# A change to a kernel

A Trainium2 kernel in raw Bass. Each change is traced through the code before it is run; then its result is given, and at the end why.

## The inputs

From the reference program:

~~~python
D_MODEL = 2048
BATCH = 1
SEQ = 256
DEPTH = 1
HEAD_DIM = 128
D_MIX = D_MODEL
POOL_WIDTH = D_MIX // 4
N_POOL_GROUPS = 4
POOL_GROUP_DIM = POOL_WIDTH // N_POOL_GROUPS
POOL_WINDOWS = (2, 4, 8, 16)
ATTN_WIDTH = D_MIX // 2
N_ATTN_HEADS = ATTN_WIDTH // HEAD_DIM
LRU_WIDTH = D_MIX - POOL_WIDTH - ATTN_WIDTH
N_LRU_BLOCKS = 4
LRU_BLOCK_DIM = LRU_WIDTH // N_LRU_BLOCKS
LRU_CONV_WIDTH = 4
LRU_C = 8.0
D_FF = ((8 * D_MODEL // 3 + 255) // 256) * 256
FFN_CONV_WIDTH = 3
Q_BLOCK = 128
N_IN = POOL_WIDTH + 3 * ATTN_WIDTH + N_ATTN_HEADS + 2 * LRU_WIDTH
EPS = 1e-6
DEPTH_2 = 2
CHUNK = 64
N_MEM = 256
N_BRANCH = 4
BRANCH_WIDTH = D_MODEL // 4
N_HEADS = BRANCH_WIDTH // HEAD_DIM
IDX_HEADS = 8
IDX_DIM = 64
TOPK_MAX = 256
ROPE_BASE = 10000.0
W = BRANCH_WIDTH
SPLIT_SIZES = (W, W, W, W, IDX_HEADS * IDX_DIM, IDX_DIM, IDX_HEADS,
               W, W, W, W,
               W, W, W, W,
               W, W,
               N_BRANCH * D_MODEL)
def setup_inputs(seed=0):
    out = dict(first_inputs(seed))
    for name, value in second_inputs(seed + 1).items():
        if name != "x":
            out[name + "_2"] = value
    return out
def setup_inputs(seed=0):
    import zlib
    import numpy as np
    out = dict(_drawn_inputs(seed))
    spreads = {}
    factors = {'lru_conv_b': 4.928,
     'lru_ba': 23.192,
     'lru_bi': 8.0,
     'ffn_conv_b': 7.256,
     'qk_norm_g_2': 8.0,
     'ret_norm_g_2': 5.935,
     'hgrn_norm_g_2': 5.833}
    for name, (base, spread) in spreads.items():
        noise = np.random.default_rng([zlib.crc32(name.encode()), seed]).standard_normal(out[name].shape)
        drawn = base * np.exp(spread * noise) if base else spread * noise
        out[name] = jnp.asarray(drawn.astype(out[name].dtype))
    for name, factor in factors.items():
        out[name] = (out[name] * factor).astype(out[name].dtype)
    return out
~~~

## The kernel

This version passes the check below. Parts that the changes do not touch are left out, as marked.

~~~python
import itertools
from contextlib import ExitStack
import numpy as np
import concourse.bass as bass
from concourse import mybir
F32 = mybir.dt.float32
F32R = mybir.dt.float32r
ALU = mybir.AluOpType
ACT = mybir.ActivationFunctionType
AX = mybir.AxisListType
P = 128
S = 256
TB = S // P
D = 2048
KD = D // P
NW = 512
NB = D // NW
KC = 2
GT = KD // KC
RING = 4
HD = 128
NH = 4
FF = 5632
NFF = FF // NW
ADA = 6 * D
AH = D // 2
X_HOME = 19
X_FROM, X_TO, X_LEFT = 14, 32, 56
# ... lines 29 to 41 stand in the diff
FAR = -1.0e30
POOL_WINDOWS = (2, 4, 8, 16)
SCALE = float(HD) ** -0.5
FRONT = ("mk0", "mk1", "mv0", "y", "p", "q0", "x", "k0", "v0", "q1", "k1", "v1", "o0", "o1", "o2", "o3", "mv1",
# ... lines 46 to 58 left out
G_FF = FRONT.index("g0")
F_TILES += [(u, j) for u in range(F_OUT + 2, G_FF) for j in range(GT)]
F_TILES += [(G_FF + i, j) for j in range(GT) for i in range(2)]
F_END = [max(t for t, (v, _) in enumerate(F_TILES) if v == u) + 1 for u in range(len(FRONT))]
# ... lines 63 to 68 left out
BLOCKS = [q * KD + 2 * s + c for s in range(GT) for q in (1, 0) for c in range(2)]
M_GATE1 = len(BLOCKS)
BLOCKS += [2 * KD + k for k in range(KD)]
M_FF = len(BLOCKS)
# ... lines 73 to 76 left out
def ada_slots(n):
    if n < X_FROM:
        first = (14, 16, 4, 6)[n % 4]
    elif n < X_TO:
        first = (X_HOME, X_HOME + 2, 4, 6, 14, 16)[(n - X_FROM) % 6]
    elif n < X_LEFT:
        first = (X_HOME, X_HOME + 2, 14, 16)[(n - X_TO) % 4]
# ... lines 84 to 99 left out
        self.kind, self.branch, self.n, self.first, self.tiles = kind, branch, n, first, tiles
        self.acts, self.dves = acts, dves
        self.end = first + tiles
SECTIONS = ((4, 0, 1, 2, 3), (0, 1, 2, 3), (0, 2, 1, 3), (0, 1))
# ... lines 104 to 120 left out
USES = layer_uses()
# ... lines 122 to 125 left out
T_A, T_B, T_C, T_M, T_OUT = (next(use.first for use in USES if use.branch == b) for b in range(5))
# ... lines 127 to 151 left out
class Steps:
    def __init__(self, eng, sem):
        self.eng, self.sem, self.base, self.count, self.outer = eng, sem, 0, 0, []
# ... lines 155 to 159 left out
    def enter(self, index, per):
        self.outer.append((self.base, self.count))
        self.base = self.base + self.count + index * per
        self.count = 0
    def leave(self, trips, per):
        assert self.count == per, (self.count, per)
        base, count = self.outer.pop()
        self.base, self.count = base, count + trips * per
def build(nc, t):
    with ExitStack() as ctx:
        def sb(name, shape, dt=F32):
            return ctx.enter_context(nc.sbuf_tensor(name, shape, dt))
        def sem(name):
            return ctx.enter_context(nc.semaphore(name))
        x = sb("x_rows", [P, TB, D])
        hT_hi = sb("hT_hi", [P, KD, S], F32R)
        hT_lo = sb("hT_lo", [P, KD, S], F32R)
# ... lines 177 to 180 left out
        R = sb("R", [P, 19456])
# ... lines 182 to 192 left out
        mod = sb("mod", [P, ADA // P])
        sc = sb("sc", [P, 336])
        pg = [ctx.enter_context(nc.psum_tensor(f"pg{b}", [P, TB, NW], F32)) for b in range(2)]
        pm_all = ctx.enter_context(nc.psum_tensor("pm", [P, 4, NW], F32))
        pm = [pm_all[:, b, :] for b in range(4)]
        def view(kb, *dims):
            n = int(np.prod(dims))
            assert int(kb * 256) + n <= 19456
            v = R[:, int(kb * 256):int(kb * 256) + n]
            names = "abcd"[:len(dims)]
            if len(dims) == 1:
                return v
            return v.rearrange(f"p ({' '.join(names)}) -> p {' '.join(names)}",
                               **{k: d for k, d in zip(names[1:], dims[1:])})
# ... lines 207 to 212 left out
        def flat(v):
            names = "abcd"[:len(v.shape) - 1]
            return v.rearrange(f"p {' '.join(names)} -> p ({' '.join(names)})")
        def V(name):
            return vec[:, VEC[name][0]:VEC[name][1]]
        def LV(name):
            return lvec[:, LVEC[name][0]:LVEC[name][1]]
# ... lines 220 to 226 stand in the diff
        sin = C("sin").rearrange("p (a d) -> p a d", a=TB)
        ssq = sc[:, 16:18]
# ... lines 229 to 270 left out
        X_, Y_, GR, GI, A_, TH = [slot(i, 4, S) for i in (1, 3, 4, 5, 6, 7)]
# ... lines 272 to 278 left out
        y_pool, y_b0, y_lru = slot(8, 4, S), slot(11, 4, S), slot(3, 4, S)
# ... lines 280 to 283 left out
        hf_2 = slot(4, KD, S)
# ... lines 285 to 310 left out
        g_cv = view(32, 4, S)
        a_f = view(36, 4, S)
# ... lines 313 to 317 left out
        U = view(0, 5, TB, NW)
# ... lines 319 to 334 left out
        rows_b = view(28, 2, TB, NW)
        rope_t = view(16, TB, NW)
        PT_b = view(28, NH, TB, S)
        T = [view(0, NH, S), view(16, NH, S), view(20, NH, S), view(24, NH, S)]
        spans = (view(10, NH * S // 4), view(8, NH * S // 2))
# ... lines 340 to 345 stand in the diff
            sem, ("vec_in", "con_in", "late_in", "cons1_in", "mem1_in", "band_in", "fw_in", "lw_in"))
        x_in = [sem(f"x_in{tb}") for tb in range(TB)]
        mem_in = [sem(f"mem_in{i}") for i in range(4)]
        ada_in = {i: sem(f"ada_in{i}") for i in sorted({load[0] for n in range(len(BLOCKS)) for load in ada_loads(n)})}
        raw_in = [sem(f"raw_in{i}") for i in range(RING)]
        ffn_ada_in = {i: sem(f"ffn_ada_in{i}") for i in range(14, 19)}
        front_in = [sem(f"front_in{i}") for i in range(RAW_DEEP)]
        out_stored, out_half, last_ready = map(sem, ("out_stored", "out_half", "last_ready"))
        hi_done, lo_done, tile_used = map(sem, ("hi_done", "lo_done", "tile_used"))
        evac_act, evac_dve = map(sem, ("evac_act", "evac_dve"))
        dve_step, act_step = map(sem, ("dve_step", "act_step"))
# ... lines 357 to 361 left out
        hT_hi_done, hm_ready, xr_ready = map(sem, ("hT_hi_done", "hm_ready", "xr_ready"))
        ssq_done, var_done, std_done = map(sem, ("ssq_done", "var_done", "std_done"))
        rows_ready, rowsT_ps, hf_done, hT_ready = map(sem, ("rows_ready", "rowsT_ps", "hf_done", "hT_ready"))
        hss_done, hstd_done, hn_ready, mem_ss, spl_done = map(
            sem, ("hss_done", "hstd_done", "hn_ready", "mem_ss", "spl_done"))
        T_ps, T_sb = map(sem, ("T_ps", "T_sb"))
        logit_ps, max_done, exp_done, P_T_ps, P_T_sb, o_ps = map(
            sem, ("logit_ps", "max_done", "exp_done", "P_T_ps", "P_T_sb", "o_ps"))
        silu_done, y_ready, y_T_ps, y_T_sb, y_split = map(
            sem, ("silu_done", "y_ready", "y_T_ps", "y_T_sb", "y_split"))
        gate_sb, gate_out, gate_in, F_split = map(sem, ("gate_sb", "gate_out", "gate_in", "F_split"))
        lam_in, lam_out = map(sem, ("lam_in", "lam_out"))
        zf_ps, zf_in, zf_out, F_ready, F_ps, F_sb, wf_hi_done, wf_ready = map(
            sem, ("zf_ps", "zf_in", "zf_out", "F_ready", "F_ps", "F_sb", "wf_hi_done", "wf_ready"))
        pool_ps, pool_sb = map(sem, ("pool_ps", "pool_sb"))
        lru_ps, lru_act, lru_dve = map(sem, ("lru_ps", "lru_act", "lru_dve"))
        ff_ps, ff_tap, ff_conv, ff_silu, aT_ready = map(
            sem, ("ff_ps", "ff_tap", "ff_conv", "ff_silu", "aT_ready"))
# ... lines 380 to 386 stand in the diff
            sem, ("xb_ready", "xT_ps", "xT_hi_done", "hk_ready", "rs_ready", "fg_in", "x_normed"))
        sw_hi_done, sw_ready, smallT_sb = map(sem, ("sw_hi_done", "sw_ready", "smallT_sb"))
# ... lines 389 to 394 left out
        P_MEM0, P_MIX, P_Y, P_MEM1, P_FF = 0, 4, 12, 20, 28
        FRONT_SSQ = TB + TB * NB
        LATE = ((52, 3, 5), (57, 5, 8), (65, 7, 9), (74, 3, 11), (85, 17, 28), (113, 1, 1), (117, 2, 3), (120, 4, 9), (134, 6, 12))
        WEIGH_FEEDS = [8, 8, 11, 11, 11, 13, 15, 17, 20, 20, 22, 23, 26, 26, 27, 30, 31, 32, 33, 35, 37, 37, 38, 40,
# ... lines 399 to 402 left out
        SCALED = 6
# ... lines 404 to 420 left out
        X_TURN = turn_after(WEIGH_FEEDS[X_LEFT - 1])
        def front_bank(u, tb=slice(None)):
# ... lines 423 to 426 left out
        def _(sp):
            def tile(g):
# ... lines 429 to 436 stand in the diff
                if g == 0:
# ... lines 438 to 441 left out
                for n in CHUNK_TURNS.get(g, ()):
                    if n == X_FROM:
                        sp.wait_ge(rowsT_ps, GT)
                    if ada_before(n) is not None:
                        sp.wait_ge(ada_used, ada_before(n) + 1)
                    for at, first, last in ada_loads(n):
                        sp.dma_start(half_slots(at, (last - first) // AH).rearrange("p a d -> p (a d)"),
                                     t["w_ada"][n][:, first:last]).then_inc(ada_in[at], 16)
                if g in (5, 6):
                    rows(g - 5)
# ... lines 452 to 458 stand in the diff
                if g == 58:
                    sp.dma_start(con1, t["con1"]).then_inc(cons1_in, 16)
                    sp.dma_start(pool_w, t["pool_w"]).then_inc(cons1_in, 16)
                if g in (112, 114, 116, 118):
                    p = (g - 112) // 2
                    sp.wait_ge(y_ready, 2)
                    sp.dma_start(mem_f1[:, 4 * p:4 * p + 4, :], t["mem_T"][:, 4 * p:4 * p + 4, :]).then_inc(mem1_in, 16)
            def tiles(group, count=GT):
                for g in range(count):
                    sp.wait_ge(lo_done, group * GT + g - RING + 1)
# ... lines 469 to 510 left out
        def _(act):
# ... lines 512 to 533 left out
            def y_transposed(occ, dest, gain=None):
                for q in range(2):
                    act.wait_ge(y_T_ps, occ * 2 + q + 1)
                    for c in range(2):
                        k = 2 * q + c
                        i = act.activation(dest[:, k, :], pm[2 + q][:, c * S:(c + 1) * S], ACT.Copy,
                                           scale=1.0 if gain is None else gain[:, k:k + 1])
                    i.then_inc(y_T_sb, 1)
# ... lines 542 to 559 left out
            def refill(p, src):
                act.activation(flat(hT_hi[:, 2 * p:2 * p + 2, :]), flat(src), ACT.Copy).then_inc(hT_hi_done, 1)
            def refill_at(g):
# ... lines 563 to 576 left out
                p, late = divmod(g - F_END[G_FF - 1], 2)
# ... lines 578 to 585 left out
            def upto(t):
                nonlocal fed
                while fed < t:
                    g = fed
                    act.wait_ge(front_in[RAW_PLACE[g]] if g < FT else raw_in[g % RING], 16 * (RAW_TURN[g] if g < FT else 1))
                    if g >= RING:
                        act.wait_ge(tile_used, g - RING + 1)
                    act.activation(w_hi[:, g % RING, :, :].rearrange("p c n -> p (c n)"), raw_at(g),
                                   ACT.Copy).then_inc(hi_done, 1)
                    u = front_takes.get(g)
                    if u is not None:
                        act.wait_ge(tile_used, F_END[u])
                        name = FRONT[u]
                        if name == "x":
                            for b in range(4):
                                i = act.activation(X_[:, b, :], front_bank(u)[:, b // 2, b % 2 * S:(b % 2 + 1) * S],
                                                   ACT.Identity, bias=V("conv_b")[:, b:b + 1],
                                                   scale=V("conv_w")[:, 4 * b + 3:4 * b + 4])
                            i.then_inc(evac_act, 1)
                        else:
                            act.activation(flat(front_dest[name]), flat(front_bank(u)), ACT.Copy,
                                           scale=SCALE if name in ("q0", "q1") else 1.0).then_inc(evac_act, 1)
                    for l in range(LAYERS):
                        tb = g - F_END[FRONT.index(f"mk{l}")] - RING
                        if 0 <= tb < TB:
                            mem_head_squares(l, tb)
                    refill_at(g)
                    fed += 1
            def modulated(p, rows, first):
                n = first + 4 * p
                for c in range(2):
                    k = 2 * p + c
                    act.activation(hT_hi[:, k, :], rows[:, k, :], ACT.Identity, bias=mod[:, n + 2 + c:n + 3 + c],
                                   scale=mod[:, n + c:n + c + 1])
                for c in range(2):
                    k = 2 * p + c
# ... lines 622 to 638 stand in the diff
                    act.wait_ge(max_done, occ * NH + h + 1)
                    for tb in range(TB):
                        i = act.activation(S_[:, h, tb, :], S_[:, h, tb, :], ACT.Exp,
                                           bias=nmax[:, 2 * h + tb:2 * h + tb + 1],
                                           accum_out=psum_of[:, 2 * h + tb:2 * h + tb + 1])
                    i.then_inc(exp_done, 1)
                def probs(h):
                    act.wait_ge(P_T_ps, occ * NH + h + 1)
                    act.activation(flat(PT[h]), pm[h][:, :], ACT.Copy).then_inc(P_T_sb, 1)
# ... lines 648 to 749 left out
            for q in range(2):
                act.wait_ge(pool_ps, q + 1)
                act.activation(flat(pool_d[:, 2 * q:2 * q + 2, :]), pm[2 + q][:, :],
                               ACT.Copy).then_inc(pool_sb, 1)
# ... lines 754 to 760 left out
            gate(0, GR, "ba")
            upto(68)
            for q in range(2):
# ... lines 764 to 771 stand in the diff
            act.wait_ge(lru_act, 1)
            act.wait_ge(F_ready, 1)
            act.wait_ge(spl_done, 1)
            for b in range(4):
                i = act.activation(A_[:, b, :], GR[:, b, :], ACT.Exp, scale=spl[:, b:b + 1])
# ... lines 777 to 783 left out
            act.activation(flat(F_t), pm[2][:, 0:TB * 8], ACT.Copy, scale=-1.0).then_inc(F_sb, 1)
            act.wait_ge(lru_act, 4)
            act.activation(flat(GR), flat(Y_), ACT.Square).then_inc(lru_act, 1)
            upto(73)
            act.wait_ge(lru_act, 5)
            act.activation(flat(GR), flat(GR), ACT.Identity, bias=1.0, scale=0.044715).then_inc(lru_act, 1)
            upto(75)
            act.wait_ge(lru_dve, 2)
            act.activation(flat(TH), flat(TH), ACT.Sqrt).then_inc(lru_act, 1)
            act.wait_ge(lru_dve, 3)
# ... lines 794 to 807 stand in the diff
                    act.activation(sq_2[n % 2][:, tb, :], x[:, tb, n * NW:(n + 1) * NW], ACT.Square,
# ... lines 809 to 813 left out
            act.activation(rstd, ssq, ACT.Sqrt).then_inc(std_done, 1)
# ... lines 815 to 821 stand in the diff
            def tap(j):
                for q in range(2):
                    act.wait_ge(ff_ps, j * 4 + q + 1)
                    for c in range(2):
                        k = 2 * q + c
                        i = act.activation(g_cv[:, k, :], pm[q][:, c * S:(c + 1) * S], ACT.Identity,
                                           bias=ff_col("ffn_b", j, k, 1), scale=ff_col("ffn_w", j, k, 3, 2))
# ... lines 829 to 863 left out
            def entry(l, n):
                act.wait_ge(xT_ps, l * NB + n + 1)
                gain = gain_0 if l == 0 else LV("norm_g")
                for c in range(4):
                    k = 4 * n + c
                    i = act.activation(hT_hi[:, k, :], pm[n % 2 * 2 + c // 2][:, c % 2 * S:(c % 2 + 1) * S], ACT.Copy,
                                       scale=gain[:, k:k + 1])
# ... lines 871 to 880 left out
            for l in range(LAYERS):
# ... lines 882 to 904 left out
                def upto(t):
                    nonlocal fed
                    while fed < t:
                        if l < LAYERS - 1 or fed < LTILES:
                            split((tile0 + fed) // GT, (fed % GT,))
                        use = TAKES.get(fed)
                        fed += 1
                        if use is not None:
                            take_use(use)
# ... lines 914 to 969 left out
                for tb in range(TB):
                    i = act.activation(small_u[:, tb, :], pm[1][:, tb * SMALL:(tb + 1) * SMALL], ACT.Copy,
                                       scale=rs[:, tb:tb + 1])
# ... lines 973 to 979 left out
                for h in range(IDX_HEADS):
                    upto(T_A + 22 + h // 2)
                    act.wait_ge(rel_ps, l * IDX_HEADS + h + 1)
                    act.activation(flat(rel[:, h, :, :]), pm[h % 4][:, :], ACT.Relu,
                                   scale=float(IDX_DIM) ** -0.5).then_inc(rel_sb, 1)
# ... lines 985 to 1005 left out
                y_transposed(2 + l * 4 + 1, br_f, gain=LV("ret_g"))
                upto(T_C + 14)
                for q in range(2):
                    act.wait_ge(T_ps, tb0 + 8 + q + 1)
# ... lines 1010 to 1015 stand in the diff
                upto(T_C + 46)
                head_std(HN0 + l * HN + 2, 8)
                upto(T_C + 52)
                y_transposed(2 + l * 4 + 2, br_f, gain=LV("hgrn_g"))
# ... lines 1020 to 1044 left out
        def _(pe):
# ... lines 1046 to 1085 left out
            def rows_T(q, rows):
                for c in range(KC):
                    k = q * KC + c
                    for tb in range(TB):
                        i = pe.transpose(pm[q % 2][:, c * S + tb * P:c * S + (tb + 1) * P],
                                         rows[:, tb, k * P:(k + 1) * P], ident)
                i.then_inc(rowsT_ps, 1)
# ... lines 1093 to 1116 left out
            def upto(t):
                nonlocal done
                while done < t:
                    u, j = F_TILES[done]
                    before = BEFORE[u]
                    if j == 0 and before is not None:
                        if FRONT[before].startswith("o"):
                            pe.wait_ge(evac_dve, V_OUT + before - F_OUT + 1)
                        else:
                            pe.wait_ge(evac_act, F_ACTS[before])
                        if FRONT[before] == "x":
                            pe.wait_ge(lru_dve, 1)
                    if j == 0 and FRONT[u] == "p":
                        pe.wait_ge(T_sb, 2)
                    if j == 0 and FRONT[u] == "q0":
                        pe.wait_ge(T_sb, 4)
                    if j == 0 and FRONT[u] == "o3":
                        pe.wait_ge(y_ready, 2)
                    if FRONT[u] == "mk0" and j % 2 == 0:
                        pe.wait_ge(hT_ready, P_MEM0 + j // 2 + 1)
                    if FRONT[u] in ("y", "o0", "mv1", "g0"):
                        pe.wait_ge(hT_ready, {"y": P_MIX, "o0": P_Y, "mv1": P_MEM1, "g0": P_FF}[FRONT[u]] + j + 1)
                    pe.wait_ge(lo_done, done + 1)
                    for c in range(KC):
                        k = j * KC + c
                        if FRONT[u] in COLUMNS:
                            for b in range(4):
                                i = column_passes(front_bank(u)[:, b // 2, b % 2 * S:(b % 2 + 1) * S], k, done % RING, c, b)
                        else:
                            for tb in range(TB):
                                i = passes(front_bank(u, tb), hT, k, tb, done % RING, c, k == 0, k == KD - 1)
                    i.then_inc(tile_used, 1)
                    done += 1
# ... lines 1150 to 1340 left out
            for l in range(LAYERS):
# ... lines 1342 to 1465 left out
                for h in range(NH):
                    pe.matmul(pm[h][:, 0:S], QK2[:, 1, h, 0:P], QK2[:, 0, h, :], start=True, stop=True)
# ... lines 1468 to 1474 stand in the diff
                y_T(2 + l * 4 + 1, U[:, 0, :, :])
                upto(T_C + 10)
                pe.wait_ge(evac_act, evac0 + 18)
                transposes(U[:, 0, :, :], (0, 1), T_ps)
                upto(T_C + 18)
                pe.wait_ge(evac_act, evac0 + 19)
                transposes(U[:, 2, :, :], (2, 3), T_ps)
                upto(T_C + 21)
                pe.wait_ge(T_sb, tb0 + 12)
# ... lines 1484 to 1500 stand in the diff
                pe.wait_ge(A_sb, l + 1)
                pe.wait_ge(evac_act, evac0 + 20)
                outs(heads_of(A_c), U[:, 1, :, :], causal_=True)
                upto(T_C + 48)
                y_T(2 + l * 4 + 2, T[2].rearrange("p h s -> p (h s)").rearrange("p (a n) -> p a n", a=TB))
# ... lines 1506 to 1528 left out
        def _(dve):
            step = Steps(dve, dve_step)
            tt, stt, ts = dve.tensor_tensor, dve.scalar_tensor_tensor, dve.tensor_scalar
# ... lines 1532 to 1594 left out
            def lower(base, p, src):
                dve.wait_ge(hT_hi_done, base + p + 1)
                k = 2 * p
                tt(flat(hT_lo[:, k:k + 2, :]), flat(src), flat(hT_hi[:, k:k + 2, :]).bitcast(F32), ALU.subtract
                   ).then_inc(hT_ready, 1)
# ... lines 1600 to 1624 left out
            def upto(t):
                nonlocal fed
                while fed < t:
                    g = fed
                    dve.wait_ge(hi_done, g + 1)
                    tt(flat(w_lo[:, g % RING, :, :]), raw_at(g),
                       flat(w_hi[:, g % RING, :, :]).bitcast(F32), ALU.subtract).then_inc(lo_done, 1)
                    if g in outs_at:
                        residual(outs_at[g])
                    for i in weighs.get(g, ()):
                        if i == 0:
                            dve.wait_ge(c_ready, 1)
                        weigh(i)
                    refill_at(g)
                    fed += 1
# ... lines 1640 to 1759 left out
            for k in (2, 1, 0):
                upto(62 - k)
                d = 3 - k
                for b in range(4):
                    src = front_bank(FRONT.index("x"))[:, b // 2, (b % 2) * S:(b % 2 + 1) * S]
# ... lines 1765 to 1818 left out
            for b in range(4):
                step(dve.tensor_tensor_scan(X_[:, b, :], A_[:, b, :], GI[:, b, :], 0.0, ALU.mult, ALU.add))
            upto(80)
# ... lines 1822 to 1828 stand in the diff
            attn_out(0, o1, final=y_ready)
# ... lines 1830 to 1832 left out
            upto(104)
# ... lines 1834 to 1840 stand in the diff
                scales = mod[:, M_FF + 4 * first:M_FF + 4 * last].rearrange("p (s c) -> p s c", c=4)[:, :, 0:2]
                tt(scales, scales, V("g_ffn")[:, 2 * first:2 * last].rearrange("p (s c) -> p s c", c=2), ALU.mult
                   ).then_inc(mod2_ready, 1)
            gain_2(0, SCALED)
# ... lines 1845 to 1861 left out
            def conv(j):
                dve.wait_ge(ff_tap, 2 * j + 2)
                for k in (1, 0):
                    d = 2 - k
                    for m in range(4):
                        src = pm[m // 2][:, (m % 2) * S:(m % 2 + 1) * S]
                        w = vec[:, bass.ds(VEC["ffn_w"][0] + (j * 4 + m) * 3 + k, 1)]
                        step(stt(g_cv[:, m, d:], src[:, 0:S - d], w, g_cv[:, m, d:], ALU.mult, ALU.add))
                    step.settle()
                dve.sem_inc(ff_conv, 1)
            def product(j, hi=aT_hi, lo=aT_lo):
# ... lines 1873 to 1880 stand in the diff
                dve.wait_ge(tile_used, G * GT + 2 * n + 2)
# ... lines 1882 to 1891 left out
            for j in range(2):
# ... lines 1893 to 1908 left out
                split(g0 + 3, range(2, 4))
# ... lines 1910 to 1916 stand in the diff
                split(g0 + 1, range(4, 6))
# ... lines 1918 to 1923 left out
                split(g0 + 3, range(2))
# ... lines 1925 to 1931 stand in the diff
            conv(j)
# ... lines 1933 to 1979 left out
            for l in range(LAYERS):
# ... lines 1981 to 2017 left out
                def upto(t):
                    nonlocal fed
                    while fed < t:
                        if l < LAYERS - 1 or fed < LTILES:
                            split((tile0 + fed) // GT, (fed % GT,))
                        use = ENDS.get(fed - RING)
                        fed += 1
                        if use is not None and use.kind == "branch":
                            merge(use)
                        elif use is not None and use.kind == "out":
                            add_out(use)
# ... lines 2029 to 2173 left out
                for h in range(NH):
                    dve.wait_ge(ret_ps, l * NH + h + 1)
# ... lines 2176 to 2184 stand in the diff
                        dve.wait_ge(o_ps, 4 + l * 8 + 2 * n + tb + 1)
                        step(dve.tensor_copy(o[:, tb, :], pm[tb][:, :]))
# ... lines 2187 to 2204 left out
                upto(T_C + 15)
                ts(flat(T[0]), flat(T[1]), -1.0, 1.0, ALU.mult, ALU.add).then_inc(K_ready, 1)
                upto(T_C + 22)
                dve.wait_ge(T_sb, 4 + l * 14 + 12)
# ... lines 2209 to 2222 stand in the diff
                pick(0)
                for n in range(2, LEVELS):
# ... lines 2225 to 2238 stand in the diff
                                span[:, :, 1:2], ALU.mult))
                    pick(n - 1)
                upto(T_C + 40)
                dve.wait_ge(A_ps, (l + 1) * LEVELS)
                dve.tensor_copy(A_c[:, :, 0, P:], pm[(LEVELS - 1) % 2 * 2][:, :].rearrange("p (h t) -> p h t", h=NH)
                                ).then_inc(A_sb, 1)
# ... lines 2245 to 2269 left out
def constants():
    s = np.arange(S)
    con = np.zeros((P, NCON), np.float32)
    def put(name, v):
        con[:, CON[name][0]:CON[name][1]] = np.asarray(v, np.float64).reshape(P, -1)
# ... lines 2275 to 2296 stand in the diff
    for g, win in enumerate(POOL_WINDOWS):
        lag = s[None, None, :] - t[:, :, None]
        band[:, :, g, :] = (np.where((lag >= 0) & (lag < win), 1.0 / np.minimum(s + 1, win), 0.0)
                            - (lag == 0))
    return con, con1, band.reshape(P, -1)
# ... lines 2302 to 2306 left out
def kernel(**inputs):
# ... lines 2308 to 2325 left out
    first = [ff("w_ffn_gate", 0), ff("w_ffn_up", 0)]
# ... lines 2327 to 2345 left out
    vec = np.concatenate(
# ... lines 2347 to 2353 left out
        axis=1)
    lvec = np.stack([np.concatenate([chunks(a["norm_g_2"][l]), chunks(a["qk_norm_g_2"][l]),
                                     chunks(a["ret_norm_g_2"][l]), chunks(a["hgrn_norm_g_2"][l])], axis=1)
                     for l in range(LAYERS)])
# ... lines 2358 to 2363 stand in the diff
        "b_f": a["b_f"][0][:, None], "c": a["c"][0], "final_g": a["final_g"],
        "pool_w": a["pool_w"][0].transpose(1, 0, 2),
        "front_w": np.concatenate(
            [w1[:, 3584:3592].reshape(KD, P, 8).transpose(1, 0, 2).reshape(P, -1),
             np.stack([a["lru_wa"][0], a["lru_wi"][0]]).transpose(2, 0, 1, 3).reshape(P, -1)], axis=1),
# ... lines 2369 to 2371 left out
    arrays = {n: np.ascontiguousarray(v) for n, v in arrays.items()}
    nc = bacc.Bacc("TRN2", target_bir_lowering=False, num_devices=1)
    t = {n: nc.dram_tensor(n, v.shape, mybir.dt.from_np(v.dtype), kind="ExternalInput").ap()
         for n, v in arrays.items()}
# ... lines 2376 to 2379 stand in the diff
~~~

## The check

Each version is built for the chip and then run in the instruction-level simulator with its race detector on. The run must end, and the outputs must be finite and agree with the reference within bounds. A version can fail by a data race, a semaphore race, a deadlock, NaN or inf, wrong values, a read of memory that it has not written, or a refusal by the build. The simulator fills memory that was never written with NaN and refuses most reads of bytes that still belong to an earlier tile.

## Change 1, to the kernel above

~~~diff
--- before.py
+++ after.py
@@ -29,13 +29,14 @@
 RAW_DEEP, RAW_DEEP_TO = RING + 1, 80
 LAYERS = 2
 LEVELS = 9
-KEYED = 2 * LEVELS - 2
+KEYED = 2 + 4 * (LEVELS - 2)
 IDX_HEADS = 8
 IDX_DIM = 64
 NSEL = 64
 ROUNDS = NSEL // 8
 SMALL = IDX_DIM + IDX_HEADS
 CHUNK = 64
+TOKENS = np.concatenate([np.arange(P), np.arange(S - 1, P - 1, -1)])
 EPS = 1e-6
 HIDDEN = -3.0e38
 TAKEN = -3.4e38
@@ -220,7 +221,7 @@
         def C(name):
             return con[:, CON[name][0]:CON[name][1]]
         ident, ones = C("ident"), C("ones")
-        levels = C("levels").rearrange("p (n t) -> p n t", t=P)
+        levels = C("levels").rearrange("p (n a t) -> p n a t", a=TB, t=P // 2)
         decay = C("decay").rearrange("p (a h t) -> p a h t", a=2, h=NH)
         visible = C("visible").rearrange("p (a s) -> p a s", a=TB)
         cos = C("cos").rearrange("p (a d) -> p a d", a=TB)
@@ -340,6 +341,17 @@
         A_c = view(28, NH, TB, S)
         sq_c = view(0, NH * S)
         PT_m = view(24, NH, TB, S)
+        def ordered(v, tb):
+            return v[:, :, 0:P] if tb == 0 else v[:, :, P:]
+        def turned(v, tb):
+            return v[:, :, 0:P] if tb == 0 else v[:, :, S - 1:P - 1:-1]
+        K_both = view(20, NH, P)
+        def queries_of_both(v, w):
+            return bass.AP(tensor=v.tensor, offset=v.offset + w,
+                           ap=[v.ap[0], [P - w, 2], [2 * w, P // (2 * w)], [1, w]])
+        def half_of(v, a, w, late):
+            e = late if a == 0 else 1 - late
+            return v.rearrange("p h (b e r) -> p h b e r", e=2, r=w)[:, :, :, e, :]
         def sections_as_scores(kb):
             return view(kb, NH, TB, S)
         vec_in, con_in, late_in, cons1_in, mem1_in, band_in, fw_in, lw_in = map(
@@ -380,7 +392,7 @@
         small_ps, small_sb, idx_ps, idx_sb, rel_ps, rel_sb, rel_used = map(
             sem, ("small_ps", "small_sb", "idx_ps", "idx_sb", "rel_ps", "rel_sb", "rel_used"))
         rope_done, ret_ps, ret_sb = map(sem, ("rope_done", "ret_ps", "ret_sb"))
-        K_ready, A_ps, A_sb = map(sem, ("K_ready", "A_ps", "A_sb"))
+        K_ready, K_packed, A_ps, A_sb = map(sem, ("K_ready", "K_packed", "A_ps", "A_sb"))
         merged_ready, mT_ps, mT_hi_done, mT_ready = map(
             sem, ("merged_ready", "mT_ps", "mT_hi_done", "mT_ready"))
         xb_ready, xT_ps, xT_hi_done, hk_ready, rs_ready, fg_in, x_normed = map(
@@ -429,8 +441,8 @@
                 sp.dma_start(raw_at(g), t["w"][g]).then_inc(front_in[RAW_PLACE[g]], 16)
             def memory(p):
                 sp.dma_start(mem_f[:, 4 * p:4 * p + 4, :], t["mem_T"][:, 4 * p:4 * p + 4, :]).then_inc(mem_in[p], 16)
-            def rows(tb):
-                sp.dma_start(x[:, tb, :], t["x"][:, tb, :]).then_inc(x_in[tb], 16)
+            def rows(tb, name="x"):
+                sp.dma_start(x[:, tb, :], t[name][:, tb, :]).then_inc(x_in[tb], 16)
             for g in range(FT):
                 if RAW_BEFORE[g] is not None:
                     sp.wait_ge(lo_done, RAW_BEFORE[g] + 1)
@@ -452,7 +464,7 @@
                 if g == X_TURN:
                     sp.wait_ge(ada_used, X_LEFT)
                 if g in (X_TURN, X_TURN + 2):
-                    rows((g - X_TURN) // 2)
+                    rows((g - X_TURN) // 2, "x_turned")
                 if g == 46:
                     sp.dma_start(b_f, t["b_f"]).then_inc(fw_in, 16)
                     sp.dma_start(small_w[:, 0:KD * 8 + 8 * P], t["front_w"]).then_inc(fw_in, 16)
@@ -622,17 +634,21 @@
                     i = act.activation(rows[:, k, :], rows[:, k, :], ACT.Identity, bias=mod[:, n + 2 + c:n + 3 + c],
                                        scale=mod[:, n + c:n + c + 1])
                 i.then_inc(hT_hi_done, 1)
-            def rows_T(occ, q, banks, dest, first=None):
+            def rows_T(occ, q, banks, dest):
                 act.wait_ge(rowsT_ps, occ * GT + q + 1)
                 for c in range(KC):
-                    k = q * KC + c
-                    src = pm[q % banks][:, c * S:(c + 1) * S]
+                    i = act.activation(dest[:, q * KC + c, :], pm[q % banks][:, c * S:(c + 1) * S], ACT.Copy)
+                i.then_inc(hf_done, 1)
+            def turned_rows_T(q, first):
+                act.wait_ge(rowsT_ps, GT + q + 1)
+                src = pm[q % 2].rearrange("p (c s) -> p c s", c=KC)
+                for tb in range(TB):
+                    for c in range(KC) if first is not None else ():
+                        n = first + 4 * q + c
+                        i = act.activation(ordered(hf_2, tb)[:, q * KC + c, :], turned(src, tb)[:, c, :], ACT.Identity,
+                                           bias=mod[:, n + 2:n + 3], scale=mod[:, n:n + 1])
                     if first is None:
-                        i = act.activation(dest[:, k, :], src, ACT.Copy)
-                    else:
-                        n = first + 4 * q + c
-                        i = act.activation(dest[:, k, :], src, ACT.Identity, bias=mod[:, n + 2:n + 3],
-                                           scale=mod[:, n:n + 1])
+                        i = act.activation(ordered(hf_2, tb)[:, q * KC:(q + 1) * KC, :], turned(src, tb), ACT.Copy)
                 i.then_inc(hf_done, 1)
             def attn_at(t, occ, S_, PT):
                 def exp(h):
@@ -764,8 +780,10 @@
                 act.wait_ge(pool_ps, q + 3)
                 for c in range(2):
                     g = 2 * q + c
-                    i = act.activation(y_pool[:, g, :], pm[2 + q][:, c * S:(c + 1) * S], ACT.Copy,
-                                       scale=V("pool_scale")[:, g:g + 1])
+                    for tb in range(TB):
+                        i = act.activation(ordered(y_pool, tb)[:, g, :],
+                                           turned(pm[2 + q].rearrange("p (c s) -> p c s", c=2), tb)[:, c, :], ACT.Copy,
+                                           scale=V("pool_scale")[:, g:g + 1])
                 i.then_inc(pool_sb, 1)
             upto(70)
             gate(1, GI, "bi")
@@ -794,14 +812,23 @@
             act.activation(flat(GR), flat(GR), ACT.Tanh, scale=0.7978845608028654).then_inc(lru_act, 1)
             attn_at(76, 0, S1[0], PT1)
             upto(89)
-            y_transposed(0, y_b0)
+            for q in range(2):
+                act.wait_ge(y_T_ps, q + 1)
+                for tb in range(TB):
+                    i = act.activation(ordered(y_b0, tb)[:, 2 * q:2 * q + 2, :],
+                                       turned(pm[2 + q].rearrange("p (c s) -> p c s", c=2), tb), ACT.Copy)
+                i.then_inc(y_T_sb, 1)
             upto(90)
             gate_row(0)
             attn_at(96, 1, S1[1], PT1)
             upto(109)
             for q in range(2):
                 act.wait_ge(y_T_ps, 2 + q + 1)
-                refill(6 + q, pm[2 + q][:, :].rearrange("p (c s) -> p c s", c=2))
+                k = 2 * (6 + q)
+                for tb in range(TB):
+                    i = act.activation(ordered(hT_hi, tb)[:, k:k + 2, :],
+                                       turned(pm[2 + q].rearrange("p (c s) -> p c s", c=2), tb), ACT.Copy)
+                i.then_inc(hT_hi_done, 1)
             def block_squares_1(n):
                 act.wait_ge(xr_ready, n + 1)
                 for tb in range(TB):
@@ -815,7 +842,7 @@
             act.wait_ge(mod2_ready, 1)
             for q in range(GT):
                 upto(135 + q)
-                rows_T(1, q, 2, hf_2, M_FF if q < SCALED else None)
+                turned_rows_T(q, M_FF if q < SCALED else None)
             upto(FT + RING)
             def ff_col(name, j, k, n, at=0):
                 return vec[:, bass.ds(VEC[name][0] + (j * 4 + k) * n + at, 1)]
@@ -1010,6 +1037,15 @@
                     act.activation(flat(T[1][:, 2 * q:2 * q + 2, :]), pm[q][:, :], ACT.Sigmoid).then_inc(T_sb, 1)
                 upto(T_C + 22)
                 heads_T(tb0 + 10, (2, 3), T[2])
+                for n in range(1, LEVELS - 1):
+                    w = 2 ** (n - 1)
+                    upto(T_C + 22 + 2 * n)
+                    act.wait_ge(A_ps, l * LEVELS + n)
+                    act.wait_ge(K_ready, l * KEYED + (1 if n == 1 else 4 * n - 4))
+                    for a in range(TB):
+                        i = act.activation(K_both.rearrange("p h (b e r) -> p h b e r", e=2, r=w)[:, :, :, a, :],
+                                           half_of(T[0][:, :, a * P:(a + 1) * P], a, w, 0), ACT.Copy)
+                    i.then_inc(K_packed, 1)
                 upto(T_C + 36)
                 act.wait_ge(evac_act, evac0 + 21)
                 act.activation(flat(U[:, 3, :, :]), flat(U[:, 3, :, :]), ACT.Silu).then_inc(silu_done, 1)
@@ -1468,7 +1504,7 @@
                     pe.matmul(pm[h][:, S + P:], QK2[:, 1, h, P:], QK2[:, 0, h, P:], start=True,
                               stop=True).then_inc(ret_ps, 1)
                 upto(T_B + 31)
-                pe.wait_ge(ret_sb, (l + 1) * NH)
+                pe.wait_ge(ret_sb, (l + 1) * 2)
                 pe.wait_ge(evac_act, evac0 + 12)
                 outs(heads_of(PT_b), U[:, 2, :, :], causal_=True)
                 upto(T_B + 40)
@@ -1484,17 +1520,22 @@
                 for n in range(LEVELS):
                     if n:
                         upto(T_C + 20 + 2 * n)
-                    pe.wait_ge(K_ready, l * KEYED + (n + 1 if n < 2 else 2 * n))
-                    Q = T[2] if n == 0 else T[3]
+                    pe.wait_ge(K_ready, l * KEYED + (n + 1 if n < 2 else 4 * n - 2))
                     bank = n % 2 * 2
-                    if n < LEVELS - 1:
+                    if n == 0:
                         for a in range(TB):
                             for h in range(NH):
                                 i = pe.matmul(pm[bank + a][:, h * P:(h + 1) * P], T[0][:, h, a * P:(a + 1) * P],
-                                              Q[:, h, a * P:(a + 1) * P], start=True, stop=True)
+                                              T[2][:, h, a * P:(a + 1) * P], start=True, stop=True)
+                    elif n < LEVELS - 1:
+                        pe.wait_ge(K_packed, l * (LEVELS - 2) + n)
+                        w = 2 ** (n - 1)
+                        for h in range(NH):
+                            i = pe.matmul(pm[bank][:, h * P:(h + 1) * P], K_both[:, h, :],
+                                          queries_of_both(T[3][:, h, :], w), start=True, stop=True)
                     else:
                         for h in range(NH):
-                            i = pe.matmul(pm[bank][:, h * P:(h + 1) * P], T[0][:, h, 0:P], Q[:, h, P:],
+                            i = pe.matmul(pm[bank][:, h * P:(h + 1) * P], T[0][:, h, 0:P], T[3][:, h, P:],
                                           start=True, stop=True)
                     i.then_inc(A_ps, 1)
                 upto(T_C + 39)
@@ -1822,7 +1863,8 @@
             dve.wait_ge(lru_act, 8)
             step(stt(flat(GR), flat(GR), 1.0, flat(Y_), ALU.add, ALU.mult))
             step.settle()
-            stt(flat(y_lru), flat(GR), 0.5, flat(X_), ALU.mult, ALU.mult).then_inc(lru_dve, 1)
+            step(stt(ordered(y_lru, 0), turned(GR, 0), 0.5, turned(X_, 0), ALU.mult, ALU.mult))
+            stt(ordered(y_lru, 1), turned(GR, 1), 0.5, turned(X_, 1), ALU.mult, ALU.mult).then_inc(lru_dve, 1)
             upto(81)
             sums_of(0)
             upto(84)
@@ -1834,7 +1876,15 @@
             attn_out(2, o1, final=y_ready)
             upto(109)
             for q in range(2):
-                lower(P_Y, 6 + q, pm[2 + q][:, :].rearrange("p (c s) -> p c s", c=2))
+                dve.wait_ge(hT_hi_done, P_Y + 6 + q + 1)
+                k = 2 * (6 + q)
+                for tb in range(TB):
+                    i = tt(ordered(hT_lo, tb)[:, k:k + 2, :], turned(pm[2 + q].rearrange("p (c s) -> p c s", c=2), tb),
+                           ordered(hT_hi, tb)[:, k:k + 2, :].bitcast(F32), ALU.subtract)
+                    if tb == 0:
+                        step(i)
+                    else:
+                        i.then_inc(hT_ready, 1)
             upto(131)
             def gain_2(first, last):
                 dve.wait_ge(ada_used, M_FF + 4 * last)
@@ -1873,8 +1923,9 @@
                 dve.wait_ge(ff_silu, j + 1)
                 dve.wait_ge(ff_ps, j * 4 + 4)
                 for q in range(2):
-                    step(tt(flat(a_f[:, 2 * q:2 * q + 2, :]), flat(g_cv[:, 2 * q:2 * q + 2, :]), pm[2 + q][:, :],
-                            ALU.mult))
+                    for tb in range(TB):
+                        step(tt(ordered(a_f, tb)[:, 2 * q:2 * q + 2, :], turned(g_cv, tb)[:, 2 * q:2 * q + 2, :],
+                                turned(pm[2 + q].rearrange("p (c s) -> p c s", c=2), tb), ALU.mult))
                 step.settle()
                 split_act(a_f, hi, lo, aT_ready)
             def down_out(G, j, n):
@@ -1910,7 +1961,7 @@
                 down_out(g0 + 2, j, 3)
                 weigh(next(gate_blocks))
             with dve.Fori(2, NFF - 2) as j:
-                step.enter(j - 2, 11)
+                step.enter(j - 2, 13)
                 g0 = G_FF + 2 + j * 3
                 advance(g0)
                 conv(j)
@@ -1925,7 +1976,7 @@
                 down_out(g0 + 2, j, 2)
                 split(g0 + 3, range(2, 4))
                 down_out(g0 + 2, j, 3)
-                step.leave(NFF - 4, 11)
+                step.leave(NFF - 4, 13)
             j = NFF - 2
             g0 = G_FF + 2 + j * 3
             advance(g0)
@@ -2176,9 +2227,11 @@
                     step(tt(PT_b[:, h, 0, :].rearrange("p (a t) -> p a t", a=2),
                             pm[h][:, 0:S].rearrange("p (a t) -> p a t", a=2), decay[:, :, h, :], ALU.mult))
                 upto(T_B + 32)
+                for h in range(NH):
+                    step(tt(PT_b[:, h, 1, P:], pm[h][:, S + P:], decay[:, 0, h, :], ALU.mult))
                 step.settle()
-                for h in range(NH):
-                    tt(PT_b[:, h, 1, P:], pm[h][:, S + P:], decay[:, 0, h, :], ALU.mult).then_inc(ret_sb, 1)
+                dve.memset(PT_b[CHUNK:, :, 0, 0:CHUNK], 0.0).then_inc(ret_sb, 1)
+                dve.memset(PT_b[0:CHUNK, :, 1, P + CHUNK:], 0.0).then_inc(ret_sb, 1)
                 def normed_rows(n, o, sq_, t):
                     upto(t)
                     for tb in range(TB):
@@ -2209,14 +2262,17 @@
                 tt(flat(T[3]), flat(T[2]), flat(T[1]), ALU.mult).then_inc(K_ready, 1)
                 def pick(n):
                     for a in range(TB):
-                        src = pm[n % 2 * 2 + a][:, :].rearrange("p (h t) -> p h t", h=NH)
                         d = A_c[:, :, a, a * P:(a + 1) * P]
                         if n == 0:
+                            src = pm[a][:, :].rearrange("p (h t) -> p h t", h=NH)
                             step(tt(d, src, ident.unsqueeze(1).to_broadcast([P, NH, P]), ALU.mult))
                         else:
+                            w = 2 ** (n - 1)
+                            src = pm[n % 2 * 2][:, :].rearrange("p (h a b r) -> p h a b r", h=NH, a=TB, r=w)
+                            mask = levels[:, n - 1, a, :].bitcast(mybir.dt.uint32).rearrange("p (b r) -> p b r", r=w)
                             step(dve.copy_predicated(
-                                d, levels[:, n - 1, :].bitcast(mybir.dt.uint32).unsqueeze(1).to_broadcast([P, NH, P]),
-                                src))
+                                half_of(d, a, w, 1),
+                                mask.unsqueeze(1).to_broadcast([P, NH, P // (2 * w), w]), src[:, :, a, :, :]))
                     step.settle()
                 upto(T_C + 25)
                 dve.wait_ge(A_ps, l * LEVELS + 1)
@@ -2225,14 +2281,16 @@
                     w = 2 ** (n - 2)
                     upto(T_C + 22 + 2 * n)
                     dve.wait_ge(A_ps, l * LEVELS + n)
-                    dve.wait_ge(K_ready, l * KEYED + 2 * n - 2)
-                    span = (flat(T[1]) if n == 2 else spans[n % 2][:, 0:NH * S // w]).rearrange(
-                        "p (b e) -> p b e", e=2)
-                    halves = lambda v: flat(v).rearrange("p (b e r) -> p b e r", e=2, r=w)
-                    shape = [P, NH * S // (2 * w), w]
-                    K_, Q_ = halves(T[0])[:, :, 0, :], halves(T[3])[:, :, 1, :]
-                    tt(K_, K_, span[:, :, 1:2].to_broadcast(shape), ALU.mult).then_inc(K_ready, 1)
-                    tt(Q_, Q_, span[:, :, 0:1].to_broadcast(shape), ALU.mult).then_inc(K_ready, 1)
+                    dve.wait_ge(K_ready, l * KEYED + 4 * n - 6)
+                    products = flat(T[1]) if n == 2 else spans[n % 2][:, 0:NH * S // w]
+                    span = products.rearrange("p (b e) -> p b e", e=2)
+                    by_block = products.rearrange("p (h a b) -> p h a b", h=NH, a=TB)
+                    shape = [P, NH, P // (2 * w), w]
+                    for v, late in ((T[0], 0), (T[3], 1)):
+                        for a in range(TB):
+                            d = half_of(v[:, :, a * P:(a + 1) * P], a, w, late)
+                            other = half_of(by_block[:, :, a, :], a, 1, 1 - late)
+                            tt(d, d, other.to_broadcast(shape), ALU.mult).then_inc(K_ready, 1)
                     upto(T_C + 23 + 2 * n)
                     if n < LEVELS - 1:
                         step(tt(spans[(n + 1) % 2][:, 0:NH * S // (2 * w)].unsqueeze(2), span[:, :, 0:1],
@@ -2275,22 +2333,24 @@
     p = np.arange(P)
     put("ident", np.eye(P))
     put("ones", np.ones((P, P)))
-    pairs = [(p[:, None] // (2 * w) == p[None, :] // (2 * w)) & (p[:, None] // w % 2 == 0)
-             & (p[None, :] // w % 2 == 1) for w in (2 ** n for n in range(LEVELS - 2))]
+    column = np.arange(P // 2)
+    pairs = [np.concatenate([(p[:, None] // w % 2 == a) & (p[:, None] // (2 * w) == column[None, :] // w)
+                             for a in range(TB)], axis=1) for w in (2 ** n for n in range(LEVELS - 2))]
     put("levels", np.stack(pairs, axis=1))
     decay = np.zeros((P, 2, NH, P))
     for h in range(NH):
         g = 1.0 - 2.0 ** (-5.0 - h)
         sp_, tp = p[:, None], p[None, :]
-        decay[:, 0, h] = np.where(sp_ // CHUNK <= tp // CHUNK, g ** np.abs(tp - sp_), 0.0)
-        decay[:, 1, h] = g ** (tp + P - sp_)
+        decay[:, 0, h] = g ** np.abs(tp - sp_)
+        decay[:, 1, h] = (g ** (tp + P - sp_))[:, ::-1]
     put("decay", decay * float(HD) ** -0.5)
-    t = s.reshape(TB, P).T
-    put("visible", np.where(s[None, None, :] // CHUNK <= t[:, :, None] // CHUNK, 0.0, HIDDEN))
+    t = TOKENS.reshape(TB, P).T
+    put("visible", np.where(TOKENS[None, None, :] // CHUNK <= t[:, :, None] // CHUNK, 0.0, HIDDEN))
     inv = np.float32(10000.0) ** (-np.arange(0, HD, 2, dtype=np.float32) / HD)
     ang = (t[:, :, None].astype(np.float32) * inv.astype(np.float32)).astype(np.float64)
     put("cos", np.cos(ang))
     put("sin", np.sin(ang))
+    t = s.reshape(TB, P).T
     con1 = np.zeros((P, NCON1), np.float32)
     con1[:, 0:TB * S] = np.where(s[None, None, :] <= t[:, :, None], 0.0, FAR).reshape(P, -1)
     band = np.zeros((P, TB, 4, S), np.float32)
@@ -2358,6 +2418,7 @@
     con, con1, band = constants()
     arrays = {
         "x": a["x"][0].reshape(TB, P, D).transpose(1, 0, 2),
+        "x_turned": a["x"][0][TOKENS].reshape(TB, P, D).transpose(1, 0, 2),
         "mem_T": a["mem_2"][0].T.reshape(KD, P, S).transpose(1, 0, 2),
         "w": np.concatenate(stream),
         "w_ada": np.stack(ada),
@@ -2376,4 +2437,4 @@
     t["out"] = nc.dram_tensor("out", (P, TB, D), F32, kind="ExternalOutput").ap()
     build(nc, t)
     r = run_bass_kernel_spmd(nc, [arrays], core_ids=[0])
-    return r.results[0]["out"].transpose(1, 0, 2).reshape(1, S, D)
+    return r.results[0]["out"].transpose(1, 0, 2).reshape(S, D)[TOKENS].reshape(1, S, D)
~~~

### Trace

1. Hunks in order.
   - Constants: `KEYED` goes from 16 to 2 + 4*7 = 30; `TOKENS` is 0..127, then 255..128.
   - `levels` is viewed as [n, 2, 64].
   - New helpers `ordered`, `turned`, `queries_of_both` and `half_of`; `K_both = view(20, NH, P)` lies in R.
   - New semaphore `K_packed`.
   - sp: the second load of `x` comes from `x_turned`.
   - act: `turned_rows_T` replaces one use of `rows_T`; the pool, b0 and hT_hi evacuations are reversed for tb = 1; a packing loop is added for n = 1..7.
   - pe: the `ret_sb` wait becomes (l+1)*2, and levels 1..7 use one matmul per head over `K_both`.
   - dve: reversed y_lru, hT_lo and FFN product; `Fori` step count 11 to 13; two memsets on PT_b; `pick` and the level products work on halves.
   - Host: masks, decay, angles, `x_turned`, output permutation.

2. Is the token order consistent? `turned` slices `S - 1:P - 1:-1`, which gives 255..128, 128 elements. `TOKENS` undoes itself, so `reshape(S, D)[TOKENS]` restores the output. The front computes in natural order and turns its results on evacuation. The `visible` mask and the angles use TOKENS, and `t = s.reshape(TB, P).T` is restored before con1 and band. Consistent.

3. Retention mask. In tile 1, position p is token 255 - p. Keys at p < 64 are tokens 192..255, and queries at p >= 64 are tokens 128..191, so those pairs must vanish: `PT_b[0:CHUNK, :, 1, P + CHUNK:]` is zeroed. In tile 0, keys 64..127 against queries 0..63 vanish: `PT_b[CHUNK:, :, 0, 0:CHUNK]`. The within-tile decay depends on |tp - sp|, unchanged by reversing both. The cross-tile decay reverses its queries with `[:, ::-1]`. `step.settle()` stands before the memsets. Two increments per layer meet (l+1)*2.

4. Step counts: `product` made 3 steps and now makes 5, so 11 + 2 = 13 in both `enter` and `leave`. That agrees.

5. Level shapes. `queries_of_both` starts at offset w, with pairs [P - w, 2], [2w, P/2w], [1, w]. For w = 1, a = 0 gives columns 1, 3, .., 127 (late halves of tile 0), and a = 1 starts at 128 and gives 128, 130, .. (early halves in turned order). That is 2*64 = 128 columns per head, 4*128 = 512 fp32, one bank. For w = 64, a = 0 gives 64..127 and a = 1 gives 128..191. `K_both` holds tile 0's early keys at e = 0 and tile 1's late keys at e = 1. The mask `(p // w % 2 == a) & (p // (2 * w) == column // w)` matches those slots. The constant's size stays 7*128 columns.

6. `K_ready` counts. Per layer: 1 from `ts(flat(T[0]), ...)`, 2 from `tt(flat(T[3]), flat(T[2]), flat(T[1]), ALU.mult)`, then four per n = 2..8, in all 2 + 28 = 30. PE waits for 4n - 2: n = 2 gives 6, n = 5 gives 18, n = 8 gives 30. DVE waits for 4n - 6: n = 2 gives 2, n = 8 gives 26. ACT waits for 4n - 4: n = 2 gives 4, both K halves (T[0] comes first in the loop); n = 7 gives 24. For n = 1 ACT waits for only 1. The read of T[0] is covered by that value.

7. Is the write of `K_both` covered too? `T = [view(0, NH, S), view(16, NH, S), view(20, NH, S), view(24, NH, S)]`, so T[2] occupies floats 5120..6143 of R. `K_both` is floats 5120..5631, the first half of T[2]. At n = 1 the ACT copy overwrites T[2]. T[2] has two readers in this stretch: PE's level-0 matmuls (`T[2][:, h, a * P:(a + 1) * P]`) and DVE's product into T[3]. The first is covered by `act.wait_ge(A_ps, l * LEVELS + n)` with value 1 for l = 0. The second signals `K_ready` = 2, which ACT does not wait for.

8. Does A_ps = 1 imply the T[3] product? PE's level 0 waits for `K_ready, l * KEYED + (n + 1 ...)` = 1 and T_sb tb0 + 12. The DVE product waits for the same T_sb stage (`dve.wait_ge(T_sb, 4 + l * 14 + 12)`) and then runs. PE and DVE are released together and neither waits for the other there. A_ps 1 therefore says nothing about K_ready 2.

9. Does the tile stream order them? DVE's product follows `upto(T_C + 22)`, so only the low splits of tiles up to T_C + 21 precede it. ACT's n = 1 follows `upto(T_C + 24)`, tiles up to T_C + 23. With a ring of 4, reuse of that slot reaches back to tile T_C + 19, and `sp.wait_ge(lo_done, group * GT + g - RING + 1)` also reaches T_C + 19's low split. Both lie before the product in DVE order. An edge would need the low split of tile T_C + 22 or later. The bodies of ACT's `split` and `take_use` are left out; no printed line gives such an edge, and the `heads_T` between them precedes the product on its T_sb.

10. Consequence: ACT may write floats 5120..5631 while DVE still reads T[2] for T[3]. The engines are independent and synchronise only through semaphores, as the Trainium skill's architecture page states. The pair is unordered in both layers: for l = 1 the wait is 30 + 1 = 31, while the product gives 32.

11. Later trips. For n = 2, A_ps 2 means level 1 has read `K_both`, so its overwrite is safe; level 1 itself waited for K_ready 2. DVE changes T[0] at n = 2 only after A_ps 2, which PE signals after `K_packed` 1, so the earlier copy has finished reading. For n = 7, A_ps 7 covers level 6 likewise. Only the first trip is open.

12. Deadlock? PE's level n stands at T_C + 20 + 2n and needs ACT to reach T_C + 22 + 2n, that is, to split tile T_C + 21 + 2n into a slot freed by tile T_C + 17 + 2n. PE has already done that tile. ACT's wait for A_ps n is level n - 1, earlier in PE order. No cycle.

13. Bank use: from n = 1 on, level n writes only `pm[n % 2 * 2]`. `pick(n - 2)` settles before DVE issues the level-n products, and PE waits for their K_ready, so refilling a bank follows its reader. For n = 1 the bank is `pm[2]`, apart from level 0's 0 and 1. Closed.

14. Weighing: masks, counts and turned evacuations hold. The fault is ACT's first `K_both` copy against DVE's read of T[2], missing the second `K_ready` increment. The forecast is that the race detector reports it; wrong values would be only a possible by-product, as timing may let the product finish first. The remaining doubt is an unseen ordering wait in the omitted helpers.

Verdict before the run: it fails with a data race (chance of passing: 9 in 100).

### Result

The version failed with a data race.

~~~text
RaceCondition: Single-core race (core 0)
WRITE(R) without proper synchronization with prior op READ(R) which is DVE instruction #1287, but this WRITE is only synchronized with DVE instructions through #1285.
Prior Instruction I-19409 : DVE TensorTensor wait:S[T_sb]>=16 out=[dt.float32@R_set+6144:[[19456, 128], [1, 1024]]] in=[dt.float32@R_set+5120:[[19456, 128], [1, 1024]], dt.float32@R_set+4096:[[19456, 128], [1, 1024]]] op=AluOpType.mult  update:S[K_ready]++1
Current Instruction I-2600 : ACT Activation wait:S[K_ready]>=1 out=[dt.float32@R_set+5120:[[19456, 128], [2, 256]]] in=[dt.float32@R_set:[[19456, 128], [256, 4], [2, 64]], 0, 1, 0] func=ActivationFunctionType.Copy 
~~~

## Trying a fix

Steps 7 to 10 found this: DVE #1287, reading `R_set+5120` (`T[2]`) and raising `K_ready` to 2, races ACT's `K_both` write there, whose wait is only `K_ready` >= 1. At n = 1 that wait must ask for 2, as `K_both` keeps its place.

~~~diff
--- before.py
+++ after.py
@@ -1042,5 +1042,5 @@
                     upto(T_C + 22 + 2 * n)
                     act.wait_ge(A_ps, l * LEVELS + n)
-                    act.wait_ge(K_ready, l * KEYED + (1 if n == 1 else 4 * n - 4))
+                    act.wait_ge(K_ready, l * KEYED + (2 if n == 1 else 4 * n - 4))
                     for a in range(TB):
                         i = act.activation(K_both.rearrange("p h (b e r) -> p h b e r", e=2, r=w)[:, :, :, a, :],
~~~

The second `K_ready` increment comes from the product that reads `T[2]`, so ACT's first write of `K_both` now follows it in both layers, at 2 and 32. That product needs only `T_sb` and tiles before T_C + 22, which ACT has passed, so no cycle appears. Later trips keep their waits, and `KEYED` stays 30. The remaining risk is a fault in code after this point that the race report hid, such as wrong values from the packed levels. Chance of passing: 88 in 100.

The patched version passed the check.

The run confirms the order in both layers under the race detector, and that no fault hidden behind the first one fails the check; the patched version was not run on a chip. The patch cures the fault and keeps the whole change. It gives up only the overlap of the first packing copy with the product. Making PE's level 0 wait for the second `K_ready` increment would also order them, but would hold back its matmuls.

## Why change 1 failed

The deciding rule, in the Trainium skill's architecture overview, is that engines run in parallel and synchronise only through semaphores, so the write has to be ordered, by a direct wait or through a chain of waits, after every read of the bytes it replaces. Before the change these lines needed no such wait: ACT filled T[2] through `heads_T` and wrote nothing over it while PE and DVE read it. A chip would be exposed too: a late product would take packed keys for T[2] and give a wrong T[3]. How often is not run.

The trace in hindsight. The forecast was right. Steps 7, 8 and 10 decided it, and they hold. Recounted: 5120 to 5631 for `K_both`, 30 increments per layer, waits of 31 against 32 for layer 1. Step 9 rested on the left-out bodies of `split` and `take_use`; the message settles for layer 0 that they give no such edge. The failing run stopped in layer 0; the patched version ran through both layers and bears out the closures of steps 2 to 6 and 11 to 13 under this check.

To carry over. When a new scratch view is laid over a live buffer, list every reader of the old contents and check that the first write is ordered after each of them; a wait that covers only the copy's source does not by itself cover the destination.
